# A change to a kernel

A Trainium2 kernel in raw Bass. Each change is traced through the code before it is run; then its result is given, and at the end why.

## The inputs

From the reference program:

~~~python
D_MODEL = 1024
BATCH = 1
SEQ = 256
DEPTH = 2
N_META = 16
BLOCK = 128
MLA_HEADS = 4
Q_LORA = 256
KV_LORA = 256
QK_NOPE = 128
QK_ROPE = 64
QK_HEAD = QK_NOPE + QK_ROPE
V_HEAD = 128
MLA_WIDTH = MLA_HEADS * V_HEAD
RET_HEADS = 4
RET_HEAD = 128
RET_WIDTH = RET_HEADS * RET_HEAD
MIX_WIDTH = MLA_WIDTH + RET_WIDTH
IN_SIZES = (Q_LORA, KV_LORA, QK_ROPE, RET_WIDTH, RET_WIDTH, RET_WIDTH, RET_WIDTH)
N_IN = sum(IN_SIZES)
D_FF = -(-(8 * D_MODEL) // (3 * 256)) * 256
ROPE_BASE = 10000.0
EPS = 1e-6
NEG_INF = -1e30
GRID_W = 64
CTX_LEN = 256
N_MIXERS = 3
N_POOL_LAYERS = len(range(0, DEPTH, N_MIXERS))
N_DIFF_LAYERS = len(range(1, DEPTH, N_MIXERS))
N_NAT_LAYERS = len(range(2, DEPTH, N_MIXERS))
D_FF_2 = ((8 * D_MODEL // 3 + 255) // 256) * 256
N_MOD = 9
POOL_WINDOWS = (2, 4, 8, 16)
POOL_GROUPS = len(POOL_WINDOWS)
POOL_GW = D_MODEL // POOL_GROUPS
DIFF_HEADS = 8
DIFF_HD = D_MODEL // DIFF_HEADS // 2
NAT_HEADS = 16
NAT_HD = D_MODEL // NAT_HEADS
def setup_inputs(seed=0):
    out = dict(first_inputs(seed))
    for name, value in second_inputs(seed + 1).items():
        if name != "x":
            out[name + "_2"] = value
    return out
def setup_inputs(seed=0):
    import zlib
    import numpy as np
    out = dict(_drawn_inputs(seed))
    spreads = {}
    factors = {'q_a_norm_g': 4.433,
     'q_norm_g': 4.878,
     'k_norm_g': 4.316,
     'mla_out_norm_g': 3.22,
     'ret_norm_g': 5.916,
     'ret_norm_b': 5.604,
     'ffn_norm_g': 3.307,
     'ada_b_2': 6.915,
     'pool_scale_2': 23.113,
     'diff_lam_2': 6.103,
     'diff_subln_g_2': 200.0,
     'ctx_2': 3.047,
     'norm_g_2': 4.728,
     'ffn_w_in_2': 2.729,
     'ffn_w_out_2': 2.731}
    for name, (base, spread) in spreads.items():
        noise = np.random.default_rng([zlib.crc32(name.encode()), seed]).standard_normal(out[name].shape)
        drawn = base * np.exp(spread * noise) if base else spread * noise
        out[name] = __import__('jax').numpy.asarray(drawn.astype(out[name].dtype))
    for name, factor in factors.items():
        out[name] = (out[name] * factor).astype(out[name].dtype)
    return out
~~~

## The kernel

This version passes the check below. Parts that the changes do not touch are left out, as marked.

~~~python
from contextlib import ExitStack
import numpy as np
import concourse.bass as bass
from concourse import mybir
F32 = mybir.dt.float32
F32R = mybir.dt.float32r
ALU = mybir.AluOpType
ACT = mybir.ActivationFunctionType
AX = mybir.AxisListType
P = 128
D = 1024
KT = D // P
# ... lines 13 to 17 left out
HEADS = 4
# ... lines 19 to 57 left out
C_ID, C_ONES, C_SEL0, C_SEL1, C_PM, C_PR, C_PD, C_MASK, C_CENTRE, C_CM = 0, 128, 896, 897, 256, 384, 512, 640, 768, 898
# ... lines 59 to 63 left out
NC_ = C_EPS + 2
M_NORM, M_LAT, M_Q, M_K, M_RET, M_MLA, NCOL = 0, 16, 22, 34, 46, 58, 70
def constant_tables():
# ... lines 67 to 80 left out
    t[:, C_MASK:C_MASK + P] = np.where(i[None, :] > i[:, None], np.float32(NEG), 0.0)
# ... lines 82 to 108 left out
def build(nc, dram, out):
    ctx = ExitStack()
    with ctx:
# ... lines 112 to 133 left out
        tab = sb("tab", [P, NC_])
# ... lines 135 to 152 left out
        with ExitStack() as mix1:
# ... lines 154 to 159 left out
            krp = sb("krp", [P, HEADS, T1], F32, mix1)
            qf = sb("qf", [P, 6, T1], F32, mix1)
# ... lines 162 to 168 left out
        kf = lat
# ... lines 170 to 178 left out
        mo = [qf[:, :, :].rearrange("p a n -> p (a n)")[:, 512 * q:512 * (q + 1)] for q in range(3)]
        mosq = [(krp if q == 0 else kf)[:, :, :].rearrange("p a n -> p (a n)")[:, 512 * (q % 2):512 * (q % 2) + 512] for q in range(3)]
# ... lines 181 to 194 left out
        gpt = ctx.enter_context(nc.psum_tensor("gpt", [P, 4, 512], F32))
# ... lines 196 to 198 left out
        mb = [mbt[:, i, :] for i in range(4)]
# ... lines 200 to 228 left out
        mla_s, mla_ss, mla_mean, mla_rcol, mla_f, mla_y, scale_ready = (sem(n) for n in (
            "mla_s", "mla_ss", "mla_mean", "mla_rcol", "mla_f", "mla_y", "scale_ready"))
# ... lines 231 to 253 left out
        ident = tab[:, C_ID:C_ID + P]
        ones = tab[:, C_ONES:C_ONES + P]
        sel = [tab[:, C_SEL0:C_SEL0 + 1], tab[:, C_SEL1:C_SEL1 + 1]]
        eps = tab[:, C_EPS:C_EPS + 1]
# ... lines 258 to 322 left out
        RO = [gflat[2], gflat[3]]
# ... lines 324 to 346 left out
        def rope1(k):
# ... lines 348 to 351 left out
            return qf[:, 4 + k - 9, :], C_PM, C_CM, C_SM
# ... lines 353 to 376 left out
        def _(sp):
# ... lines 378 to 384 left out
            sp.dma_start(tab[:, 0:C_CM], dram["tab"][:, 0:C_CM]).then_inc(tab_in, 16)
# ... lines 386 to 388 left out
            def rest(i):
                a = slice(REST[i], REST[i + 1])
                sp.dma_start(tab[:, a], dram["tab"][:, a]).then_inc(rest_in, 16)
# ... lines 392 to 458 left out
        def _(pool):
            nc.gpsimd.memset(mhalf[:, :], -0.5).then_inc(half_ready, 1)
            pool.wait_ge(half_ready, 1)
            def load_ada(f):
                for ph in range(4):
# ... lines 464 to 466 left out
                    def pair(i, count):
# ... lines 468 to 472 left out
                    with pool.Fori(0, PAIRS[ph] - 1) as i:
                        pair(i, n)
                    pair(PAIRS[ph] - 1, final)
# ... lines 476 to 483 left out
            def rope(r0, k, item, n, ra, ready):
# ... lines 485 to 488 left out
                nc.gpsimd.tensor_tensor(ra[:, k % 2, :], tile, tab[:, cc:cc + n], ALU.mult).then_inc(rot_c, 1)
# ... lines 490 to 503 left out
            for L in range(DEPTH):
# ... lines 505 to 528 left out
                if L == DEPTH - 1:
                    pool.wait_ge(cs_mean, 1)
                    c = slice(M_CTX, M_CTX + 2)
# ... lines 532 to 549 left out
            def o_power(g):
                pool.wait_ge(o_mean, g + 1)
                c = slice(M_O + 4 * g, M_O + 4 * g + 4)
# ... lines 553 to 562 left out
        def _(pe):
# ... lines 564 to 581 left out
            def norm_rows(ni):
                tt = token_tiles(NORMS[ni][1])
                pe.wait_ge(rcol_ready, chain(ni) + 1)
                for j, (t0, c0, size) in enumerate(tt):
                    last = mm(mb[1][:, t0 + c0:t0 + c0 + size], rcol[:, j:j + 1].to_broadcast([P, P]), ident[:, c0:c0 + size],
                              start=True, stop=True)
                last.then_inc(row_ready, 1)
            def keep_clock(n, bank, x=None):
                x = tab[:, 0:T1] if x is None else x
# ... lines 591 to 610 left out
            def context_rows():
                pe.wait_ge(cs_rcol, 1)
                for j in range(2):
                    last = mm(mb[3][:, j * P:(j + 1) * P], rcol[:, M_CTX + j:M_CTX + j + 1].to_broadcast([P, P]), ident,
# ... lines 615 to 632 left out
            def half_rows(ni, c):
                pe.wait_ge(hrcol_ready, half_chain(ni, c) + 1)
                for j in range(2):
                    last = mm(mb[1 + 2 * c][:, j * P:(j + 1) * P], rcol[:, 2 * c + j:2 * c + j + 1].to_broadcast([P, P]), ident,
                              start=True, stop=True)
                last.then_inc(hrow_ready, 1)
            def gemm_half(p, b, kt, banks, hi, lo, c, done, at=None, between=None):
# ... lines 640 to 642 left out
                a = slice(c * SEQ, (c + 1) * SEQ)
# ... lines 644 to 651 left out
            def gemm_part(b, hi, lo, c, ks, ready, r0, done=False):
                a = slice(c * SEQ, (c + 1) * SEQ)
# ... lines 654 to 741 left out
            def xn(ni, n):
                a = slice(XN_AT[ni], XN_AT[ni] + n)
                return (lambda k: xn_hi[:, k, a]), (lambda k: xn_lo[:, k, a])
            def mid(f, n):
                a = slice(MID_AT[f], MID_AT[f] + n)
# ... lines 747 to 785 left out
            def perm(r0, k, item, n, ready, bank):
# ... lines 787 to 790 left out
                mm(bank[:, 0:n], tab[:, cp:cp + P], tile, start=True, stop=True).then_inc(perm_ready, 1)
            def layer1(L):
# ... lines 793 to 800 left out
                def v_turn(r):
                    for j, (t0, tn_) in enumerate(MTOK if r else TOK):
                        for h in range(HEADS):
                            o, z = VT[j][0:tn_, h * P:(h + 1) * P], zv[:, h, t0:t0 + tn_]
                            if r:
                                last = nc.tensor.transpose(o, z, ident)
                            else:
                                last = mm(o, z, tab[:, C_CENTRE:C_CENTRE + P], start=True, stop=True)
# ... lines 809 to 827 left out
                def rows(bank, c, tt, step):
                    for j, (t0, c0, size) in enumerate(tt):
                        r = rcol[:, c + j * step:c + j * step + 1].to_broadcast([P, P])
                        last = mm(bank[:, t0 + c0:t0 + c0 + size], r, ident[:, c0:c0 + size], start=True, stop=True)
# ... lines 832 to 869 left out
                def r_pv(h):
# ... lines 871 to 873 left out
                    else:
                        pe.wait_ge(evac_done, done_at(base + S_RV + 1))
                    for j, (t0, tn_) in enumerate(TOK):
                        last = mm(RO[h % 2][:, t0:T1], v_ret[0:tn_, j, h * P:(h + 1) * P],
                                  ret_p[0:tn_, h % 2, RET_AT[j]:RET_AT[j] + T1 - t0], start=(j == 0), stop=(j == 2))
                    last.then_inc(rpv_done, 1)
                def gate(m, ks, thin=None):
                    tile_gemm(T_RG + m, 4 if m == 0 else 0, KT, hi, lo, ks, thin)
                def q_thin(k):
                    for i in range(2 * k, 2 * k + 2):
                        q, h = i // HEADS, i % HEADS
                        if q not in m_tiles(L):
                            continue
                        t0, tn_ = MTOK[q]
                        last = mm(mb[1][0:tn_, i:i + 1], qsq[:, h, t0:t0 + tn_], ones[:, 0:1], start=True, stop=True)
                        if i == 11:
                            last.then_inc(q_col, 1)
                def k_thin(k):
                    for i in range(2 * k, 2 * k + 2):
                        t0 = TT1[i // HEADS][0]
                        last = mm(mb[0][:, i:i + 1], ksq[:, i % HEADS, t0:t0 + P], ones[:, 0:1], start=True, stop=True)
                        if i == 11:
                            last.then_inc(k_col, 1)
                def r_thin(k):
                    for i in range(2 * k - 4, 2 * k - 2) if k >= 2 else ():
                        t0 = TT1[i // HEADS][0]
                        last = mm(RO[0][:, i:i + 1], sqb[:, i % HEADS, t0:t0 + P], ones[:, 0:1], start=True, stop=True)
                        if i == 11:
                            last.then_inc(ret_col, 1)
                first, second = range(0, KT // 2), range(KT // 2, KT)
                tile_gemm(T_KPE, 0, KT, hi, lo)
                pe.wait_ge(lat_t, L * 4 + 4)
                pe.wait_ge(late_scale, 4 * L + 4)
                v_turn(0)
                pe.wait_ge(lat_ready, L * 4 + LORA_T)
                for m in range(4):
                    q_gemm(T_Q + m, KT + m * LORA_T)
                r_scores(0)
                perm(L * ROPES1, 8, rope1(8), T1, lambda e: e.wait_ge(kpe_ready, 2 * L + 2), ROT2[0])
                for m in range(2):
                    q_gemm(T_Q + 4 + m, m * LORA_T)
                r_scores(1)
                pe.wait_ge(lat_ready, L * 4 + 4)
                kv_gemm(0, 4)
                r_pv(0)
                kv_gemm(1, 8)
                r_scores(2)
                r_pv(1)
                kv_gemm(2, 12)
                for k in (9, 10):
                    perm(L * ROPES1, k, rope1(k), T1, lambda e, k=k: e.wait_ge(qr_gain, L * 2 + k - 8), ROT2[k % 2])
                r_scores(3)
                kv_gemm(3, 0)
                r_pv(2)
                pe.wait_ge(rot_s, L * ROPES1 + 11)
                pe.wait_ge(qk_sq, L * 19 + 11)
                def qk_thin(k):
                    if k < 6:
                        q_thin(k)
                        return
                    pe.wait_ge(qk_sq, L * 19 + 19)
                    k_thin(k - 6)
                gate(0, first, qk_thin)
                r_pv(3)
                gate(0, second, qk_thin)
                gate(1, first, lambda k: k_thin(k + 2))
                wait_evac(pe, L, T_KV + 7)
                pe.wait_ge(rp_ready, L * HEADS + 4)
                pe.wait_ge(q_mean, L + 1)
                v_turn(1)
                gate(1, second)
                pe.wait_ge(k_rcol, L + 1)
                pe.wait_ge(v_ready, L * 6 + 6)
                for h in range(HEADS):
                    rows(mb[h], M_K + h, TT1, 4).then_inc(k_row, 1)
                pe.wait_ge(osq_ready, L * HEADS + 4)
                gate(2, range(KT), r_thin)
                def ret_rows(hs):
                    for h in hs:
                        rows(gflat[(h + 2) % 4], M_RET + h, TT1, 4).then_inc(ret_row, 1)
# ... lines 954 to 959 stand in the diff
                        mm(a, qf[:, h, t0:end], kf[:, h, 0:end], start=True, stop=False)
                        mm(a, qf[:, 4 + h // 2, t0:end], krp[:, h, 0:end], start=False, stop=False)
                        last = mm(o[0:tn_, w + t0:w + end], ident[:, 0:tn_], tab[:, C_MASK:C_MASK + tn_], start=False, stop=True)
                    last.then_inc(mla_s, 1)
                def m_turn(q):
                    tn_ = MTOK[q][1]
                    pe.wait_ge(mla_exp, turn_of(L, q) + 1)
                    for j in range(q + 1):
                        t0, ks = MTOK[j]
                        for h in range(HEADS):
                            last = nc.tensor.transpose(mb[2 if q == 0 else j][0:ks, h * tn_:(h + 1) * tn_],
                                                       prob[q][0:tn_, h, t0:t0 + ks], ident[0:tn_, 0:tn_])
                    last.then_inc(mla_turn, 1)
                def m_pv(q):
                    tn_ = MTOK[q][1]
                    pe.wait_ge(mla_pt, turn_of(L, q) + 1)
                    for h in range(HEADS):
                        for j in range(q + 1):
                            ks = MTOK[j][1]
                            last = mm(MO[q][0:tn_, h * P:(h + 1) * P], turned[q][j][0:ks, h * tn_:(h + 1) * tn_],
                                      v_ret[0:ks, j, h * P:(h + 1) * P], start=(j == 0), stop=(j == q))
                    last.then_inc(mla_o, 1)
                def mo_turn(q):
                    tn_ = MTOK[q][1]
                    pe.wait_ge(mla_y, turn_of(L, q) + 1)
                    for h in range(HEADS):
                        last = nc.tensor.transpose(MO_T[q][h // 2][:, h * tn_:(h + 1) * tn_], mo[q][0:tn_, h * P:(h + 1) * P],
                                                   ident[0:tn_, 0:tn_])
                    last.then_inc(mla_ot, 1)
                pe.wait_ge(an_ready, L + 1)
                pe.wait_ge(rope_done, L * ROPES1 + 11)
                m_scores(2)
                gate(3, range(KT))
                pe.wait_ge(ret_rcol, L + 1)
                ret_rows((0, 1))
                wait_evac(pe, L, T_RG + 2)
                wait_evac(pe, L, T_RG + 3)
                ret_rows((2, 3))
                pe.wait_ge(ret_v, L * 4 + 2)
                if L == 0:
                    m_scores(0)
                m_scores(1)
                m_turn(2)
                c0, n = OUT_TOK[L]
                def hi(k):
                    at = (MO_AT if k < HEADS else Y_AT)[L] + c0
                    return (cn_hi if k < HEADS else xn_hi)[:, k, at:at + n]
                def lo(k):
                    at = (MO_AT if k < HEADS else Y_AT)[L] + c0
                    return (cn_lo if k < HEADS else xn_lo)[:, k, at:at + n]
                def out_part(b, ks):
                    s = 2 * (pl + S_OUT // 2) + b
                    pe.wait_ge(lo_ready, done_at(s))
                    pe.wait_ge(evac_done, free_at(s))
                    for k in ks:
                        if k >= HEADS and b == 0:
                            pe.wait_ge(y_ready, L * HEADS + k - HEADS + 1)
                        for m in range(2):
                            o = gp[b][m][:, 0:n]
                            j = m * KT + k
                            mm(o, w_hi[b][:, j, :], hi(k), start=(k == HEADS), stop=False)
                            mm(o, w_hi[b][:, j, :], lo(k), start=False, stop=False)
                            last = mm(o, w_lo[b][:, j, :], hi(k), start=False, stop=False)
                    return last
                def out_tokens(b, q):
                    first = MTOK[2][0] - c0
                    a = slice(0, n) if b == 1 else slice(first, n) if q == 2 else slice(0, first)
                    for k in range(HEADS):
                        if b == 0:
                            pe.wait_ge(mo_lo, HEADS * turn_of(L, q) + k + 1)
                        for m in range(2):
                            o = gp[b][m][:, a]
                            j = m * KT + k
                            mm(o, w_hi[b][:, j, :], hi(k)[:, a], start=False, stop=False)
                            mm(o, w_hi[b][:, j, :], lo(k)[:, a], start=False, stop=False)
                            last = mm(o, w_lo[b][:, j, :], hi(k)[:, a], start=False, stop=(q == 1 and k == HEADS - 1))
                    return last
                out_part(0, (4, 5))
                m_pv(2)
                if L == 0:
                    m_turn(0)
                m_turn(1)
                out_part(0, (6,))
                if L == 0:
                    m_pv(0)
                m_pv(1)
# ... lines 1046 to 1063 left out
            def mix_in(c, g):
# ... lines 1065 to 1070 left out
                for j in range(2):
                    o = gflat[g][:, j * SEQ:(j + 1) * SEQ]
                    a = slice(c * SEQ + j * P, c * SEQ + (j + 1) * P)
                    for k in range(2):
                        t = slice(4 * (g % 2) + 2 * k, 4 * (g % 2) + 2 * k + 2)
# ... lines 1076 to 1081 left out
            def mix_out(c, g):
                pe.wait_ge(z_ready, 4 * c + g + 1)
                for m in range(2):
                    for j in range(2):
                        t0 = j * (SEQ - BAND)
                        band = tab[:, C_BAND + (2 * g + j) * BAND:C_BAND + (2 * g + j + 1) * BAND]
# ... lines 1088 to 1157 left out
            def v_part(p, t):
# ... lines 1159 to 1163 left out
                a = slice(t * P, (t + 1) * P)
# ... lines 1165 to 1199 left out
            def d_scores(u):
# ... lines 1201 to 1204 left out
                for j in range(2):
                    a = slice(64 * j, 64 * j + 64)
                    last = mm(mb[j][:, :], dq[a, h, q * P:(q + 1) * P], dk[a, h, :], start=True, stop=True)
                last.then_inc(ms_ready, 1)
            def d_turn(u):
# ... lines 1210 to 1214 left out
                for j in range(4):
                    last = nc.tensor.transpose(mb[2][:, j * P:(j + 1) * P], dp[:, u % 2, 0, j * P:(j + 1) * P], ident)
# ... lines 1217 to 1227 left out
            def o_turned(g):
                pe.wait_ge(o_y, g + 1)
                for i in range(4):
                    last = nc.tensor.transpose(mb[2][:, i * P:(i + 1) * P], dy[:, i * P:(i + 1) * P], ident)
# ... lines 1232 to 1276 left out
        def _(act):
# ... lines 1278 to 1293 left out
            def mix_high(L, m):
                a = slice(XN_AT[2 * L], XN_AT[2 * L] + T1)
# ... lines 1296 to 1305 left out
            def norm2_half(ni, l, which, c, ks):
                for k in ks:
# ... lines 1308 to 1311 left out
                    a = slice(c * SEQ, (c + 1) * SEQ)
# ... lines 1313 to 1436 left out
            def layer1(L):
# ... lines 1438 to 1465 left out
                def kv_tiles(h):
                    tile(T_KV + 2 * h, kf[:, h, :])
                    tile(T_KV + 2 * h + 1, zv[:, h, :])
                def ret_out(h):
                    act.wait_ge(rpv_done, L * HEADS + h + 1)
                    A(zq[:, h, :], RO[h % 2][:, 0:T1], ACT.Copy).then_inc(ro_ready, 1)
# ... lines 1472 to 1492 left out
                for m in range(4):
                    tile(T_Q + m, qf[:, m, :])
                mix_split(2)
                for m in range(4, 6):
                    tile(T_Q + m, qf[:, m, :])
# ... lines 1498 to 1516 left out
                def m_exp(q):
                    t0, tn_ = MTOK[q]
                    end = t0 + tn_
                    act.wait_ge(mla_nm, 3 if L == 0 and q < 2 else turn_of(L, q) + 1)
                    for h in range(HEADS):
                        o, w = (RO[1], 288 + 16 * h) if q == 0 else (RO[h // 2], 144 * (h % 2)) if q == 1 else (mb[h], 0)
                        u = 4 * q + h
                        last = A(prob[q][0:tn_, h, 0:end], o[0:tn_, w:w + end], ACT.Exp, bias=sm[0:tn_, 1, u:u + 1],
# ... lines 1525 to 1746 left out
        def _(dve):
# ... lines 1748 to 1781 left out
            def half_columns(ni, c):
                h = half_chain(ni, c)
                cols = slice(2 * c, 2 * c + 2)
# ... lines 1785 to 1829 left out
            def scaled_half(ni, c, k):
                l, which = HALF_MOD[ni]
                t_sem, _, done, x0 = half_of(ni, c)
                a = slice(c * SEQ, (c + 1) * SEQ)
# ... lines 1834 to 1838 left out
            def lo_half(ni, c, k):
                l, which = HALF_MOD[ni]
                _, h_sem, done, x0 = half_of(ni, c)
                a = slice(c * SEQ, (c + 1) * SEQ)
# ... lines 1843 to 1853 left out
            def mix_low(L, m):
                dve.wait_ge(xh_ready, 2 * L * KT + m + 1)
                a = slice(XN_AT[2 * L], XN_AT[2 * L] + T1)
                V.scalar_tensor_tensor(xn_lo[:, m, a], R[:, m, 0:T1], col(vec1, L * NV1 + V_ATTN + m), xn_hi[:, m, a].bitcast(F32),
                                       ALU.mult, ALU.subtract).then_inc(xn_ready, 1)
            def scaled(ni, k, l, which, n, side):
                for c in range(n // SEQ):
                    a = slice(c * SEQ, (c + 1) * SEQ)
# ... lines 1862 to 1864 left out
            def norm2(ni, xi, l, which):
                n = NORMS[ni][1]
                dve.wait_ge(row_ready, whole(ni) + 1)
                def lo(k):
                    dve.wait_ge(xh_ready, xi * KT + k + 1)
                    for c in range(n // SEQ):
                        a = slice(XN_AT[ni] + c * SEQ, XN_AT[ni] + (c + 1) * SEQ)
# ... lines 1872 to 1892 left out
            def ffn(p0, f, n, residual, nxt, ni, gate=None, late=(), scaled_by=None):
# ... lines 1894 to 1904 left out
                for half, (up, cnt) in enumerate(((FF_A // 2, FF_A), (FF_B // 2, FF_B))):
# ... lines 1906 to 1921 left out
                    def hidden_lo(j, b):
                        dve.wait_ge(mid_h, j0 + j + 1)
                        a = slice(MID_AT[f], MID_AT[f] + n)
# ... lines 1925 to 2056 left out
            def late_low(ni, m):
                c0, n = NORMS[ni]
                dve.wait_ge(xh_ready, ni * KT + m + 1)
                a = slice(XN_AT[ni], XN_AT[ni] + n)
# ... lines 2061 to 2095 left out
            def rope(r0, k, item, n, ra, rb, bank):
                tile, _, _, cs = item
                dve.wait_ge(perm_ready, perms_to(r0 // ROPES1, k) + 1 if r0 < DEPTH * ROPES1 else perms_to(DEPTH, 8) + k + 1)
                V.tensor_tensor(rb[:, k % 2, :], bank[:, 0:n], tab[:, cs:cs + n], ALU.mult).then_inc(rot_s, 1)
# ... lines 2100 to 2102 left out
            def rope_swapped(L, k):
# ... lines 2104 to 2106 left out
                V.tensor_tensor(x, x, tab[:, cs:cs + T1], ALU.mult).then_inc(rot_s, 1)
# ... lines 2108 to 2110 left out
            def layer1(L):
# ... lines 2112 to 2150 left out
                def cn_low(i):
                    dve.wait_ge(lat_h, L * 4 + i + 1)
                    a = slice(CN_AT, CN_AT + T1)
# ... lines 2154 to 2169 left out
                def q_squares(n):
                    for m in (2 * n, 2 * n + 1):
                        wait_evac(dve, L, T_Q + m)
                        V.tensor_tensor(qsq[:, m, :], qf[:, m, :], qf[:, m, :], ALU.mult).then_inc(qk_sq, 1)
                def decay(h):
# ... lines 2175 to 2177 left out
                    for j, (t0, tn_) in enumerate(TOK):
                        a = slice(RET_AT[j], RET_AT[j] + T1 - t0)
                        last = V.tensor_tensor(ret_p[0:tn_, h % 2, a], RS[h % 2][0:tn_, a],
                                               tab[0:tn_, C_DEC + h * T1:C_DEC + h * T1 + T1 - t0], ALU.mult)
                    last.then_inc(rp_ready, 1)
                def k_squares(h):
# ... lines 2184 to 2186 left out
                    V.tensor_tensor(ksq[:, h, :], kf[:, h, :], kf[:, h, :], ALU.mult).then_inc(qk_sq, 1)
# ... lines 2188 to 2205 left out
                for h in range(HEADS):
                    a = slice(64 * (h % 2), 64 * (h % 2) + 64)
                    V.tensor_tensor(qsq[a, h, :], qsq[a, h, :], qsq[a, 4 + h // 2, :], ALU.add).then_inc(qk_sq, 1)
                for k in (4, 5):
                    V.tensor_scalar(qf[:, k, :], qf[:, k, :], col(lv, V_QR), None, ALU.mult).then_inc(qr_gain, 1)
# ... lines 2211 to 2232 left out
                for h in range(HEADS):
                    dve.wait_ge(k_row, L * 4 + h + 1)
                    V.scalar_tensor_tensor(kf[:, h, :], kf[:, h, :], gqk[:, 0:1], mb[h][:, 0:T1], ALU.mult, ALU.mult)
                    last = V.scalar_tensor_tensor(krp[:, h, :], kpe[:, :], sel[h % 2], mb[h][:, 0:T1], ALU.mult, ALU.mult)
                last.then_inc(an_ready, 1)
                dve.wait_ge(ret_col, L + 1)
                V.scalar_tensor_tensor(mcol[:, M_RET:M_RET + 12].rearrange("p (t h) -> p t h", h=HEADS),
                                       RO[0][:, 0:12].rearrange("p (t h) -> p t h", h=HEADS), 1.0 / P,
# ... lines 2241 to 2243 left out
                def scores_of(q):
                    if q == 0:
                        return RO[1][0:16, 288:352].rearrange("p (h n) -> p h n", n=16)
# ... lines 2247 to 2249 left out
                def m_max(q):
                    tn_ = MTOK[q][1]
                    c = slice(4 * q, 4 * q + 4)
                    dve.wait_ge(mla_s, 3 if L == 0 and q < 2 else turn_of(L, q) + 1)
# ... lines 2254 to 2260 left out
                def m_inverse(q):
                    tn_ = MTOK[q][1]
                    c = slice(4 * q, 4 * q + 4)
# ... lines 2264 to 2269 left out
                def m_mean(q):
                    tn_ = MTOK[q][1]
                    c = slice(4 * q, 4 * q + 4)
# ... lines 2273 to 2282 left out
                def m_y(q):
                    tn_ = MTOK[q][1]
                    c = slice(4 * q, 4 * q + 4)
# ... lines 2286 to 2293 left out
                def m_lo(q):
                    t0, tn_ = MTOK[q]
                    a = slice(MO_AT[L] + t0, MO_AT[L] + t0 + tn_)
# ... lines 2297 to 2315 left out
                for h in range(HEADS):
                    dve.wait_ge(y_h, L * HEADS + h + 1)
                    a = slice(Y_AT[L], Y_AT[L] + T1)
# ... lines 2319 to 2384 left out
            def derive(l, w):
                n = l * 3 + w
                dve.wait_ge(ada_used, 2 + (n + 1) * 3 * KT)
                o = slice(n * KT, (n + 1) * KT)
                g = vec2[:, W_NORM + n * KT:W_NORM + (n + 1) * KT].unsqueeze(2).to_broadcast([P, KT, 2])
                s = slice((3 * n + 1) * KT, (3 * n + 2) * KT)
                t = slice((3 * n + 2) * KT, (3 * n + 3) * KT)
# ... lines 2392 to 2487 left out
            def o_stats(g):
                a = slice(4 * g, 4 * g + 4)
# ... lines 2490 to 2589 left out
def lay_out(a):
# ... lines 2591 to 2653 left out
    d["tab"] = constant_tables()
# ... lines 2655 to 2665 left out
~~~

## The check

Each version is built for the chip and then run in the instruction-level simulator with its race detector on. The run must end, and the outputs must be finite and agree with the reference within bounds. A version can fail by a data race, a semaphore race, a deadlock, NaN or inf, wrong values, a read of memory that it has not written, or a refusal by the build. The simulator fills memory that was never written with NaN and refuses most reads of bytes that still belong to an earlier tile.

## Change 1, to the kernel above

~~~diff
--- before.py
+++ after.py
@@ -954,6 +954,16 @@
                 def m_scores(q):
                     t0, tn_ = MTOK[q]
                     end = t0 + tn_
+                    if q == 2:
+                        for pair in ((0, 1), (2, 3)):
+                            for h in pair:
+                                mm(mb[h][:, 0:end], qf[:, h, t0:end], kf[:, h, 0:end], start=True, stop=False)
+                                mm(mb[h][:, t0:end], ident[:, :], tab[:, C_MASK:C_MASK + P], start=False, stop=False)
+                            for h in pair:
+                                r = slice(64 * (h % 2), 64 * (h % 2) + 64)
+                                last = mm(mb[h][:, 0:end], qf[r, 4 + h // 2, t0:end], krp[r, h, 0:end], start=False, stop=True)
+                        last.then_inc(mla_s, 1)
+                        return
                     for h in range(HEADS):
                         o, w = (RO[1], 288 + 16 * h) if q == 0 else (RO[h // 2], 144 * (h % 2)) if q == 1 else (mb[h], 0)
                         a = o[0:tn_, w:w + end]
~~~

### Trace

1. Single hunk, inside `m_scores(q)` on the PE queue. For `q == 2` a new branch replaces the head loop. It touches PSUM `mb[0..3]`, SBUF `qf`, `kf`, `krp`, `ident` and the mask columns of `tab`, and semaphore `mla_s`. The nope and mask products keep 128 rows, the rope product is cut to 64 rows, and the order becomes nope, mask, rope, in head pairs. For q = 0 and 1 the old loop stays.

2. Shapes. The old offsets `144 * (h % 2)` and `288 + 16 * h` give ends 16 and 144 for q = 0, 1, so MTOK[2] starts at 144. T1 = 16 + 256 = 272, hence tn_ = 128 and end = 272. The new `mb[h][:, 0:end]` is 128 partitions × 272 fp32 = 1088 bytes, inside a 2 KiB bank. `mb[h][:, t0:end]` is 128 columns, matching `tab[:, C_MASK:C_MASK + P]`, and `ident[:, :]` equals the old `ident[:, 0:tn_]`.

3. Does the half contraction drop a nonzero term? `krp[:, h, :]` is written from `kpe[:, :], sel[h % 2]` times the row. The two selector columns' values are set in left-out lines. The printed partner is `a = slice(64 * (h % 2), 64 * (h % 2) + 64)` with `qsq[a, h, :] + qsq[a, 4 + h // 2, :]`: head h's rope query lives in rows 64·(h%2) of tile 4 + h//2. The old full product was right only if krp zeroed the other head's rows. Head 0 reads rows 0–63 of tile 4, head 1 rows 64–127 of tile 4, head 2 rows 0–63 of tile 5, head 3 rows 64–127 of tile 5. Only products with a zero factor disappear.

4. Flags, head 0: nope has `start=True`, which clears the bank's written bits, overwrites columns 0–271 and sets their bits. Mask on 144–271 adds. Rope with `start=False, stop=True` adds on 0–271. Between these, head 1 starts in `mb[1]`, a different bank of `gpt`/`mbt`-style [P, 4, 512] storage (`mbt[:, i, :]`), so its clear cannot touch head 0. Trip two does the same for banks 2 and 3. Adding rope after the mask leaves masked entries hugely negative, and the mask adds 0 elsewhere, so softmax is unaffected beyond rounding.

5. Can row tiles collide? The Trainium skill's PSUM page says two TensorE writes from different row tiles of one tiling mode into one bank × quadrant raise a collision. Rope for head 0 uses rows 0–63 into bank 0, and rope for head 1 uses rows 64–127 into bank 1. In the second pair the banks are 2 and 3. No bank receives both half tiles.

6. What about the full-row mask product followed by rope in rows 64–127 of the same bank, heads 1 and 3? The full product occupies all row groups, including the half's, so these are not disjoint tiles that run side by side. The TensorE page states matmuls start and complete in program order; only weight loads move ahead, and only when row groups do not conflict or the background weight buffer is the target. Head 1's mask and its rope are additionally separated by head 0's rope. `r_pv` likewise mixes contraction heights in one bank, though only from row 0, so it does not by itself settle the row-64 case.

7. Legality: both operands of each rope product start at partition 0 or 64 together, and a 64-row height is a valid array tile. All are SBUF operands with output partitions 0–127. `d_scores` issues the same form, `dq[a, h, ...]` with `dk[a, h, :]` into `mb[j]`.

8. Semaphore: `last` is bound to head 3's rope after both pairs, and `then_inc(mla_s, 1)` fires once per call, as before. At L = 0 the calls 2, 0, 1 give 1, 2, 3, agreeing with `3 if L == 0 and q < 2 else turn_of(L, q) + 1`. Because matmuls complete in order, the increment covers banks 0–3. No count moves, so no wait starves.

9. Producers and earlier readers: before the call stand `pe.wait_ge(an_ready, L + 1)` and `pe.wait_ge(rope_done, L * ROPES1 + 11)`. `an_ready` is on the DVE's last `krp` write, which also reads `mb[3]`; its queue is FIFO, so kf, krp and the reads of mb[0..2] precede it. The new branch reads subsets of the same bytes. `return` skips only the old loop. Later reuse of qf, kf and krp through `mo` and `mosq` sits behind the chain started by mla_s.

10. Forecast: the riskiest access is `krp[r, h, 0:end]` accumulating from rows 64–127 into `mb[1]` and `mb[3]` after full-height products. It is closed by `for h in pair`, which gives each bank one half tile, together with in-order matmul completion. Residual doubt lies in how a detector treats full versus half tiles in one bank. A pass is expected.

Verdict before the run: it passes the check (chance of passing: 86 in 100).

### Result

The version passed the check. It also gave the right result on a Trainium2 chip.

## Why change 1 passed

A near version failed with a data race:

~~~text
PsumBankConflict: PSUM bank conflict (core 0): PE WRITE(gpt) and the earlier PE WRITE(gpt) both use PSUM bank 3, partitions 0-31, and nothing orders them: the earlier instruction is PE instruction #747 and engine PE is only synchronized with PE instructions through #738. PSUM collision: two Tensor Engine matmuls from different row tiles (stationary operands at SBUF partitions 0 and 64, tiling mode 64x32) write the same PSUM bank quadrant (partitions 0-15 and 0-15) without ordering. The PE array runs different row tiles of one tiling mode concurrently; on trn2 this is NRT error 1004 (PSUM_COLLISION) at 4 or more fp32 columns per matmul and silently wrong sums at 1-2 columns.
[cut]
~~~

From that version to this one:

~~~diff
--- before.py
+++ after.py
@@ -955,15 +955,20 @@
                     t0, tn_ = MTOK[q]
                     end = t0 + tn_
-                    def place(h):
-                        return (RO[1], 288 + 16 * h) if q == 0 else (RO[h // 2], 144 * (h % 2)) if q == 1 else (mb[h], 0)
-                    for pair in ((0,), (1,), (2,), (3,)) if q == 0 else ((0, 3), (1, 2)):
-                        for h in pair:
-                            o, w = place(h)
-                            mm(o[0:tn_, w:w + end], qf[:, h, t0:end], kf[:, h, 0:end], start=True, stop=False)
-                            mm(o[0:tn_, w + t0:w + end], ident[:, 0:tn_], tab[:, C_MASK:C_MASK + tn_], start=False, stop=False)
-                        for h in pair:
-                            o, w = place(h)
-                            r = slice(64 * (h % 2), 64 * (h % 2) + 64)
-                            last = mm(o[0:tn_, w:w + end], qf[r, 4 + h // 2, t0:end], krp[r, h, 0:end], start=False, stop=True)
+                    if q == 2:
+                        for pair in ((0, 1), (2, 3)):
+                            for h in pair:
+                                mm(mb[h][:, 0:end], qf[:, h, t0:end], kf[:, h, 0:end], start=True, stop=False)
+                                mm(mb[h][:, t0:end], ident[:, :], tab[:, C_MASK:C_MASK + P], start=False, stop=False)
+                            for h in pair:
+                                r = slice(64 * (h % 2), 64 * (h % 2) + 64)
+                                last = mm(mb[h][:, 0:end], qf[r, 4 + h // 2, t0:end], krp[r, h, 0:end], start=False, stop=True)
+                        last.then_inc(mla_s, 1)
+                        return
+                    for h in range(HEADS):
+                        o, w = (RO[1], 288 + 16 * h) if q == 0 else (RO[h // 2], 144 * (h % 2)) if q == 1 else (mb[h], 0)
+                        a = o[0:tn_, w:w + end]
+                        mm(a, qf[:, h, t0:end], kf[:, h, 0:end], start=True, stop=False)
+                        mm(a, qf[:, 4 + h // 2, t0:end], krp[:, h, 0:end], start=False, stop=False)
+                        last = mm(o[0:tn_, w + t0:w + end], ident[:, 0:tn_], tab[:, C_MASK:C_MASK + tn_], start=False, stop=True)
                     last.then_inc(mla_s, 1)
                 def m_turn(q):
~~~

The weak point is the 64-row rope product. Odd heads read stationary and moving operands at partition 64, even heads at 0.

The deciding rule is in the message and the Trainium skill's PSUM page: two matmuls from different row tiles of one tiling mode must not write one bank and quadrant at the same time.

In this version `if q == 2:` restricts the cut. Each head writes its own `mb[h]`, so `mb[0]` and `mb[2]` take half tiles only from rows 0–63, and `mb[1]` and `mb[3]` only from rows 64–127. `d_scores` keeps the same parity in `mb[0]` and `mb[1]`. For q = 0 and 1 the product is again the full `krp[:, h, 0:end]`.

The near version cut every q. The message gives bank 3, partitions 0-15 and mode 64x32, which fits q = 0 with tn_ = 16: all four heads share `RO[1]`, which is `gflat[3]`. Rope products of an even and an odd head then hit one quadrant; the message does not name the heads. Two full-height products stood between successive heads' rope products, and the checker still found no ordering. Its q = 1 pairs also put both parities into each of `RO[0]` and `RO[1]` (the message is cut, so it does not show whether that is reported too).

The trace in hindsight. The forecast was right. Step 5 decided it: in the new branch no bank receives half tiles from both row positions.

Step 9 is false where it says "`return` skips only the old loop": it also skips the trailing `last.then_inc(mla_s, 1)`, which the branch replaces with its own, as step 8 counts.

Step 10 credits the wrong line: `for h in pair` stood in the near version too. The destination `mb[h]`, one bank per head, is what gives each bank one half tile, and in-order completion alone was not accepted between row tiles.

Step 3 rests on selector values in left-out lines, step 2 on left-out `MTOK` and `T1`, step 8 on left-out `turn_of`, and step 9's reuse of qf, kf and krp on left-out waits.

The pass settles for the checker the doubt in steps 6 and 10 about full and half products in one bank. The correct chip run agrees, without proving every timing.

To carry over. When a matmul's contraction is cut to 64 rows at partition 0 or 64, list for each PSUM bank and quadrant the start rows of all its half-height writers; full-height matmuls issued between two of them were not accepted as ordering here.
